# A change to a kernel

A Trainium2 kernel in raw Bass. Each change is traced through the code before it is run; then its result is given, and at the end why.

## The inputs

From the reference program:

~~~python
D_MODEL = 1024
BATCH = 1
SEQ = 512
DEPTH = 1
MEM_LEN = 256
A_HEADS = 8
A_HEAD_DIM = 64
A_WIDTH = A_HEADS * A_HEAD_DIM
MOBA_BLOCK = 256
MOBA_TOPK = 3
Q_BLOCK = 128
G_HEADS = 4
G_WIDTH = D_MODEL - A_WIDTH
G_HEAD_V = G_WIDTH // G_HEADS
G_KEY_WIDTH = G_WIDTH // 2
G_HEAD_K = G_KEY_WIDTH // G_HEADS
G_GATE_RANK = 16
G_GATE_NORM = 16.0
G_CHUNK = 64
MIX_WIDTH = A_WIDTH + G_WIDTH
IN_SPLITS = (A_WIDTH, A_WIDTH, A_WIDTH, G_KEY_WIDTH, G_KEY_WIDTH, G_WIDTH, G_GATE_RANK, G_WIDTH)
IN_COLS = 3 * A_WIDTH + 2 * G_KEY_WIDTH + G_WIDTH + G_GATE_RANK + G_WIDTH
X_HEADS = 4
X_HEAD_DIM = D_MODEL // X_HEADS
D_FF = 4 * D_MODEL
RP_BUCKETS = 32
RP_MAX_DIST = 128
EPS = 1e-6
GMLP_WIDTH = 512
GMLP_GROUPS = 4
GMLP_GROUP_DIM = GMLP_WIDTH // GMLP_GROUPS
CHUNK = 128
ATTN_PATTERNS = ((128, 1), (512, 4), (2048, 16))
N_ATTN_GROUPS = len(ATTN_PATTERNS)
HEADS_PER_GROUP = 4
HEAD_DIM = 128
ATTN_GROUP_WIDTH = HEADS_PER_GROUP * HEAD_DIM
ROPE_DIM = HEAD_DIM // 4
def setup_inputs(seed=0):
    out = dict(first_inputs(seed))
    for name, value in second_inputs(seed + 1).items():
        if name != "x":
            out[name + "_2"] = value
    return out
def setup_inputs(seed=0):
    import zlib
    import numpy as np
    out = dict(_drawn_inputs(seed))
    spreads = {}
    factors = {'norm_xattn': 8.0,
     'norm_mem': 6.001,
     'b_gate_2': 8.0,
     'ln_v_bias_2': 5.854,
     'norm_mlp': 3.855}
    for name, (base, spread) in spreads.items():
        noise = np.random.default_rng([zlib.crc32(name.encode()), seed]).standard_normal(out[name].shape)
        drawn = base * np.exp(spread * noise) if base else spread * noise
        out[name] = __import__('jax').numpy.asarray(drawn.astype(out[name].dtype))
    for name, factor in factors.items():
        out[name] = (out[name] * factor).astype(out[name].dtype)
    return out
~~~

## The kernel

This version passes the check below. Parts that the changes do not touch are left out, as marked.

~~~python
import math
from contextlib import ExitStack
from itertools import chain
import numpy as np
import concourse.bass as bass
from concourse import mybir
F32 = mybir.dt.float32
F32R = mybir.dt.float32r
I32 = mybir.dt.int32
ACT = mybir.ActivationFunctionType
ALU = mybir.AluOpType
AX = mybir.AxisListType
P = 128
T = 512
TT = T // P
# ... lines 16 to 25 left out
B_HEADS, B_DIM = 4, 128
PATTERNS = 3
RADIUS = 64
# ... lines 29 to 85 left out
        self.kind, self.banks, self.fill = kind, banks, fill
        self.n, self.h, self.p = n, h, p
        self.out, self.major, self.src, self.dst = out, major, src, dst
        self.rows, self.half, self.bank, self.blk, self.mid = rows, half, bank, blk, mid
        self.first, self.splits = first, splits
        self.ready, self.qk_ready, self.after = ready, qk_ready, after
# ... lines 92 to 97 left out
        self.part, self.sum_a, self.sq = part, sum_a, sq
# ... lines 99 to 104 left out
class Schedule:
# ... lines 106 to 112 left out
        self.mine, self.coming = [], [self.unit(("first", t)) for t in range(4)]
# ... lines 114 to 130 left out
    def add(self, kind, banks=(), counts=(), **more):
        fields = dict(more)
        for name, n in dict(counts).items():
            fields[name] = self.count(name, n)
        st = Step(kind, list(banks), [self.fill(b) for b in banks], **fields)
        (self.items if self.body is None else self.body).append(st)
        return st
# ... lines 138 to 180 left out
        elif kind in UNITS:
# ... lines 182 to 185 left out
        self.before = (list(self.fills), dict(self.counts), self.group, self.n_units, self.n_raw, self.n_down)
# ... lines 187 to 218 left out
    def bank_steps(self, out, major, src, rows=KC, banks=4, halves=1, ready=None, blk=0, mid=None, dst=None, p=None,
# ... lines 220 to 222 left out
        self.mine = self.coming
# ... lines 224 to 229 left out
        for i in range(steps):
# ... lines 231 to 258 left out
            counts = {"up": {"sq": 1}, "mix": {"yg": 1}, "merge": {"hi": 1, "merged": 1}, "rope": {"packed": 1}, "vx": {"hi": 1}}.get(out, {})
            together_at = (i % 2 == 1) if pairs else i == steps - 1
            halves_ready = halved if i == steps - 1 else None
            st = self.add("gemm", [bank], counts, out=out, major=major, src=src, rows=rows, half=half,
                          first=(b == 0), splits=splits, splits_lo=splits_lo, units=[self.placed(u) for u in self.mine],
                          ready=ready if i == (1 if pairs else steps - 1 if fused else 0) else None, bank=bank, nth=b, halved=halves_ready, blk=blk, mid=mid, dst=dst, p=p,
                          after=after, part=self.count("lo_a", 0))
# ... lines 266 to 290 left out
    def products(self, dst, first=False, last=False):
        g = self.group
        self.group += 1
        self.mine = self.coming
        self.coming = self.units_of(g + 1)
        if self.body is not None and self.group == self.before[2] + 4:
            for u, slot in zip(self.coming, self.again):
                u.slot = slot
        place = {u.slot: j for j, u in enumerate(self.mine)}
# ... lines 300 to 307 left out
        for j in range(7):
# ... lines 309 to 316 left out
            yield self.add("product", banks, n=j, dst=dst, first=first, last=last, splits=splits,
                           units=[self.placed(self.mine[j])], held=held, of=ends, sum_a=sums, sq=squared)
        self.last_bank = bank + 1
def at(count, turn, plus=0):
    value, growth = count
    if turn is None or growth == 0:
        return value + plus
    assert value + plus > 0
# ... lines 325 to 331 stand in the diff
WINDOW = 2 * P
BAND_PLACES = [(0, RADIUS, WINDOW - RADIUS), (1, 0, WINDOW), (2, 0, WINDOW), (3, 0, WINDOW - RADIUS)]
PAIRS = [(j, i) for i in range(TT) for j in range(i)]
def make_schedule():
    s = Schedule()
# ... lines 337 to 341 left out
    def scale_rms(src, tt, at_):
        if at_ == "evac":
            at_ = ready()
        return s.add("scale_rms", src=src, n=tt, ready=at_)
    def scale_by(src, tt):
        st = s.add("scale", counts={"rstd": 1, "xn": 1}, src=src, n=tt)
        if tt == 0:
            s.scaled = st.xn
    def scale(src, tt, at_):
        scale_rms(src, tt, at_)
        scale_by(src, tt)
    def transposed(tiles, gains, dst, src, of=None):
        chunks = [4, 5, 6, 7, 0, 1, 2, 3] if src == "mix" else list(range(KC))
        st = s.add("turn", range(KC), {"hi": KC}, tiles=tiles, gains=gains, dst=dst, src=src, chunks=chunks,
                   ready=all_out() if src == "mix" else None, of=of)
# ... lines 357 to 369 left out
        st = s.add("moments", (), {"rstd": 1}, mode=mode, n=tt, yg=yg, mean=s.added["mix" if mode == "mix" else (mode, tt)])
# ... lines 371 to 374 left out
        st = s.add("apply", (), counts, mode=mode, n=tt, chunks=halves, rstd=[s.rstd_at[mode, tt], 0],
                   made=None if from_psum else [s.gained[mode, tt], 0], ready=s.gained[mode, tt] if from_psum else None)
# ... lines 377 to 381 left out
        st = s.add("again", (), {"rstd": 1, "sq_sum": 2}, n=tt, xrows=s.applied[tt], mean=s.added["again", tt])
        s.rstd_at["again", tt] = st.rstd[0]
    def gain(tt):
        st = s.add("gain", (), {"xn": 2}, n=tt, rstd=[s.rstd_at["again", tt], 0])
        s.scaled_at[tt] = st.xn
    def turn2(mode, tt):
        b = 4 + tt % 2 * 2
        st = s.add("turn2", (b, b + 1), mode=mode, n=tt, xn=s.scaled_at[tt])
        s.turned[tt] = st
        return filled_by(st)
# ... lines 392 to 407 left out
    def filled_by(st):
        return [(b, f, 1) for b, f in zip(st.banks, st.fill)]
    def run_mlp(dst, after_last, last):
        def up(after=None):
            s.gemm("up", "T", "act", pairs=True, dst=dst, after=after)
# ... lines 413 to 417 left out
        up()
        down(first=True)
        up()
        down()
        s.begin_loop((CHUNKS - 4) // 2)
        for _ in range(2):
            up()
            down()
        s.end_loop()
        up()
        for st in s.products(dst, last=True):
            pass
        after_last(filled_by(st))
        last(s.bank_steps("add", "tok", "act", rows=4, halves=2, dst=dst, by_tile=True, after=filled_by(st)))
# ... lines 432 to 476 left out
        st = s.add("mem_turn", banks, {"hi": len(chunks)}, chunks=chunks, xn=s.scaled)
# ... lines 478 to 520 left out
    st = s.add("og_turn", (4, 5, 6, 7), {"hi": 4})
# ... lines 522 to 528 left out
    def qk_split(h, evicted, earlier=None):
        s.add("qk_split", h=h, ready=evicted, of=earlier)
    def qk(banks, h, evicted=None):
        st = s.add("ca_qk", banks, {"smax": 1, "nmax": 1}, h=h, rstd=x_rstd)
        if evicted is not None:
# ... lines 534 to 551 left out
    pv = [s.add("ca_pv", (6, 7), {"hi": 2}, h=0, ready=filled_by(t[0]))]
# ... lines 553 to 555 left out
    xo = s.ahead(s.bank_steps("add", "tok", "mid", dst="x", blk=0, in_parts=True))
    def xo_part(h):
        s.add("part", of=xo, n=h, ready=filled_by(pv[h]))
        s.add("split", splits=[s.split_of(s.coming[h], s.early_free)])
    qk((6, 7), 2, first_done[2:4])
    pv.append(s.add("ca_pv", (4, 5), {"hi": 2}, h=1, ready=filled_by(t[1])))
# ... lines 562 to 566 left out
    pv.append(s.add("ca_pv", (6, 7), {"hi": 2}, h=2, ready=filled_by(t[2])))
    pv.append(s.add("ca_pv", (4, 5), {"hi": 2}, h=3, ready=filled_by(t[3])))
# ... lines 569 to 571 left out
    tile_by_tile(s.bank_steps("add", "tok", "mid", dst="x", blk=1), lambda tt: scale("x", tt, "evac"))
# ... lines 573 to 609 left out
    s.gemm("up", "T", "act", ready=act_ready, pairs=True)
    run_mlp("x", lambda taken: s.add("load2", ready=taken), first_end)
    go(s.project0, 16)
    for p in range(PATTERNS):
        s.gemm("v2", "tok", "act", p=p)
        v_ready, mine = ready(), roped[0]
# ... lines 616 to 618 left out
        qk = s.add("bt_qk", qk_banks(0), {"smax": 1}, h=0, p=p, roped=mine)
        for h in range(B_HEADS):
            go(steps, 1)
            t = s.add("bt_t", t_banks, h=h, p=p, ready=filled_by(qk))
            early = p > 0 and h + 1 < B_HEADS
            if early:
                qk = s.add("bt_qk", qk_banks(h + 1), {"smax": 1}, h=h + 1, p=p, roped=mine)
# ... lines 626 to 632 stand in the diff
        if p + 1 == PATTERNS:
            v_done, steps = ready(), s.bank_steps("u", "T", "act")
            go(steps, 1)
            s.add("bt_pv", (7,), h=h, p=p, ready=filled_by(t))
# ... lines 637 to 650 left out
    s.add("ybsplit", counts={"hi": 1}, ready=filled_by(ya))
    for n in range(2, 4):
        s.gemm("gate", "T", "act", blk=n)
    s.gemm("bra", "T", "mid", rows=4, halves=2, mid=0, ready=filled_by(ya))
# ... lines 655 to 662 left out
    for tt in range(TT):
        st = next(steps)
        s.gained["mix", tt] = filled_by(first[tt]) + filled_by(st)
# ... lines 666 to 685 left out
    s.gemm("up", "T", "act", pairs=True, halved=turned_at[2] + turned_at[3], of=of)
# ... lines 687 to 701 left out
def two_blocks(nc, a, out):
    s = make_schedule()
    with ExitStack() as ctx:
        def sem(name):
            return ctx.enter_context(nc.semaphore(name))
        slab_bytes = 212800 + 8 * 1024
        base = -(-nc.sbuf_base // 64) * 64
        ctx.enter_context(nc.sbuf_tensor("slab", [P, slab_bytes], mybir.dt.uint8, align_bytes=64))
# ... lines 710 to 736 left out
        ident = const("ident", [P])
# ... lines 738 to 759 left out
        own = const("own", [P])
# ... lines 761 to 820 left out
        top_, low_ = slice(0, 2 * P), slice(2 * P, T)
# ... lines 822 to 828 left out
        n_band, n_own = TT * WINDOW, len(OWN) * P
        p_band = [slot(f"p_band{n}", 4, [n_band], n * 4 * n_band) for n in range(2)]
        p_own = [slot(f"p_own{n}", 4, [n_own], n * 4 * n_own) for n in range(2)]
        p_b = lambda st: (p_band if st.p == 0 else p_own)[st.h % 2]
        pt_band, pt_own = slot("pt_band", 4, [n_band], 8 * n_band), slot("pt_own", 4, [n_own], 8 * n_own)
        pt_b = lambda st: pt_band if st.p == 0 else pt_own
        v_b = slot("v_b", 3, [TT, 4 * P])
        u_b = [slot(f"u_b{p}", (0, 5, 1)[p], [B_HEADS, T]) for p in range(PATTERNS)]
# ... lines 837 to 845 left out
        psum = ctx.enter_context(nc.psum_tensor("banks", [P, 8, 512], F32))
        bias_dram = nc.dram_tensor("bias_dram", [A_HEADS, REL], F32).ap()
        skew_dram = nc.dram_tensor("skew_dram", [A_HEADS, P, REL], F32).ap()
        stat_dram = nc.dram_tensor("stat_dram", [PATTERNS, T, B_HEADS * 2], F32).ap()
        share_dram = nc.dram_tensor("share_dram", [PATTERNS, T * B_HEADS], F32).ap()
        bank_done = [sem(f"bank_done{b}") for b in range(8)]
        bank_free = [sem(f"bank_free{b}") for b in range(8)]
# ... lines 853 to 864 left out
        x_rows = sem("x_rows")
        x_in = [sem(f"x_in{tt}") for tt in range(TT)]
        mem_in, cols_in, ident_in, const_in, glr_in, table_in = (
            sem(n) for n in ("mem_in", "cols_in", "ident_in", "const_in", "glr_in", "table_in"))
        glr_hi, glr_lo, gate_abs, gate_log, cum_made = (sem(n) for n in ("glr_hi", "glr_lo", "gate_abs", "gate_log", "cum_made"))
# ... lines 870 to 875 stand in the diff
        qk_hi, qk_lo = sem("qk_hi"), sem("qk_lo")
        smax, shares_made, row_scored = sem("smax"), sem("shares_made"), sem("row_scored")
        px_made = sem("px_made")
        bias_out, skew_out, near_in = sem("bias_out"), sem("skew_out"), sem("near_in")
# ... lines 880 to 948 left out
        def copies_of(st):
# ... lines 950 to 958 left out
                return va[:, b, :], full, 1.0, b != 1
            if st.out == "qa":
                return qa[:, b, :], full, A_DIM ** -0.5, b % 2 == 0
            if st.out == "ka":
# ... lines 963 to 969 stand in the diff
            return BAND if p == 0 else OWN
        block = ctx.enter_context(nc.Block())
        @block.sync
        def _(sp):
            for tt in range(TT):
                sp.dma_start(x[:, tt, :], a["x"][P * tt:P * tt + P, :]).then_inc(x_in[tt], 16)
                if tt == 1:
                    sp.dma_start(ident[:], a["ident"]).then_inc(ident_in, 16)
# ... lines 978 to 980 left out
            def load(kind, slot, tile, free, turn):
                wait(sp, lo_w, at(free, turn))
                t = at(tile, turn)
                src = a["weights"][t] if isinstance(t, int) else a["weights"][bass.ds(t, 1)].rearrange("o p w -> p (o w)")
                if kind == "raw":
                    sp.dma_start(w_raw[:, slot, :], src).then_inc(raw_in[slot], 16)
                else:
                    sp.dma_start(w_down[:, slot, :], src).then_inc(down_in[slot], 16)
# ... lines 989 to 1010 left out
            for tt in range(TT):
                for half in range(2):
                    cols_of = slice(512 * half, 512 * half + 512)
# ... lines 1014 to 1016 left out
        @block.tensor
        def _(pe):
# ... lines 1019 to 1028 left out
            def gemm(st, turn):
                if st.fused is None:
                    return
                if st.halved is not None:
# ... lines 1033 to 1038 left out
                for k in range(st.rows):
# ... lines 1040 to 1042 left out
                    if st.rows == 4 and st.out == "add" and st.first and st.half == 0 and k == 0:
                        pe.wait_ge(lo_a, at(st.part, turn))
                    if st.ready is not None:
# ... lines 1046 to 1054 left out
            def contract(st, k, tile, tokens=None):
                slot = st.units[tile][1]
                b, n = st.bank, st.nth
                if st.src == "mid":
                    m = k // 4 if st.mid is None else st.mid
                    act = (mid_hi[m][:, k % 4, :], mid_lo[m][:, k % 4, :])
                elif st.src == "memT":
# ... lines 1062 to 1100 left out
            def handle(st, turn):
# ... lines 1102 to 1109 left out
                elif k == "turn2":
                    src = h_tok if st.mode == "final" else y
# ... lines 1112 to 1129 left out
                elif k == "turn":
                    in_turn = lambda tt: (0, 1, 2, 4, 5, 6, 7, 3) if tt == 0 else range(KC)
                    for n, tt in [(n, tt) for tt in range(st.tiles) for n in in_turn(tt)]:
# ... lines 1133 to 1139 left out
                        if n == 0 and st.of in (None, "opening"):
                            pe.wait_ge(xn_made, at(st.src, turn, tt + 1))
# ... lines 1142 to 1167 left out
                elif k == "level":
# ... lines 1169 to 1181 left out
                    else:
                        for half in range(2):
                            for kind in range(2):
                                begin(SIDE[2 * half + kind], st.fill[2 * half + kind], turn)
                            for n in range(4):
                                tt, pair = 2 * half + n // 2, n % 2
                                for kind in range(2):
                                    rows, b = slice(64 * kind, 64 * kind + 64), SIDE[2 * half + kind]
# ... lines 1190 to 1193 left out
                elif k == "k_turn":
                    pe.wait_ge(far_made, 2)
                    for n in range(2 * (TT - 1)):
# ... lines 1197 to 1199 left out
                        mm = pe.transpose(psum[:, b, n % 4 * P:n % 4 * P + P], k_far[:, pair, j * P:j * P + P], ident[:])
# ... lines 1201 to 1212 left out
                elif k == "glaout":
                    for n in range(4):
                        begin(SIDE[n], st.fill[n], turn)
                    for i in range(TT):
                        b = SIDE[i]
                        for pair in range(2):
                            both = slice(2 * pair * P, 2 * pair * P + 2 * P)
# ... lines 1220 to 1227 left out
                elif k == "mem_turn":
                    pe.wait_ge(xn_made, at(st.xn, turn, MT))
                    for n, c in enumerate(st.chunks):
# ... lines 1231 to 1233 left out
                        for tt in range(MT):
                            mm = pe.transpose(psum[:, b, n % 2 * M + tt * P:n % 2 * M + tt * P + P], memn[:, tt, c * P:c * P + P], ident[:])
                        if n % 2 == 1:
                            mm.then_inc(bank_done[b], 1)
                elif k == "og_turn":
                    for c, b in enumerate(st.banks):
                        begin(b, st.fill[c], turn)
                        for tt in range(TT):
                            mm = pe.transpose(psum[:, b, tt * P:tt * P + P], sg[:, tt, c * P:c * P + P], ident[:])
                        mm.then_inc(bank_done[b], 1)
                elif k == "sa_qk":
                    for n, (head, i, bank, c0) in enumerate(SCORE_PLACES):
                        rows, b = slice(64 * head, 64 * head + 64), st.banks[bank]
# ... lines 1247 to 1250 left out
                        mm = pe.matmul(psum[:, b, c0:c0 + P * (i + 1)], qa[rows, st.n, i * P:i * P + P], ka[rows, st.n, 0:P * (i + 1)],
# ... lines 1252 to 1256 left out
                elif k == "sa_t":
                    for n in range(2 * len(CAUSAL)):
                        head, block = divmod(n, len(CAUSAL))
                        b = st.banks[n // 4]
                        if block == 0:
# ... lines 1262 to 1264 left out
                        mm = pe.transpose(psum[:, b, n % 4 * P:n % 4 * P + P], p_a[(2 * st.n + head) % 4][:, block * P:block * P + P], ident[:])
# ... lines 1266 to 1278 left out
                    mm.then_inc(bank_done[b], 1)
                elif k == "bt_t":
                    blocks, src = blocks_of(st.p), p_b(st)
                    wait_ready(pe, st.ready, turn)
                    for n in range(len(blocks)):
# ... lines 1284 to 1291 stand in the diff
                    pe.wait_ge(qk_lo, 2 * st.h + 2)
                    for n in range(2):
                        b = st.banks[n]
                        begin(b, st.fill[n], turn)
                        for tt in (2 * n, 2 * n + 1):
# ... lines 1297 to 1302 left out
                elif k == "ca_t":
                    pe.wait_ge(px_made, st.h + 1)
                    for mt in range(MT):
                        b = st.banks[mt]
                        begin(b, st.fill[mt], turn)
                        for tt in range(TT):
                            mm = pe.transpose(psum[:, b, tt * P:tt * P + P], p_x[st.h][:, tt, mt * P:mt * P + P], ident[:])
# ... lines 1310 to 1320 left out
                elif k == "bt_qk":
                    pe.wait_ge(roped, at(st.roped, turn, 1))
                    q_b, k_b = qk_b["q"][st.p], qk_b["k"][st.p]
                    if st.p == 0:
                        for i, lo, w in BAND_PLACES:
# ... lines 1326 to 1328 left out
                            c0, k0 = i % 2 * WINDOW + lo, i * P - RADIUS + lo
                            mm = pe.matmul(psum[:, b, c0:c0 + w], q_b[:, st.h, i * P:i * P + P], k_b[:, st.h, k0:k0 + w],
# ... lines 1331 to 1338 left out
                                           k_b[:, st.h, i * P:i * P + P], start=True, stop=True)
                        mm.then_inc(bank_done[b], 1)
                elif k == "bt_pv":
                    for b, fill in zip(st.banks, st.fill):
                        begin(b, fill, turn)
# ... lines 1344 to 1362 stand in the diff
                        mm.then_inc(bank_done[7], 1)
                elif k == "spatial":
                    pe.wait_ge(ws_in, 32)
                    pe.wait_ge(vn_made, TT)
                    for g in range(4):
# ... lines 1368 to 1373 left out
        @block.scalar
        def _(act):
# ... lines 1376 to 1380 left out
            def split(st, turn):
                for n, slot, kind, raw, load, free in st.splits:
# ... lines 1383 to 1391 left out
                    act.activation(w_hi[:, slot, :], landed(kind, raw), ACT.Copy).then_inc(hi_w, 1)
            def part_hi(st, j, turn):
                if part_sums[j]:
                    act.wait_ge(sum_a, at(st.sum_a, turn, part_sums[j]))
                act.activation(a_hi[:, j], parts[j], ACT.Copy).then_inc(hi_a, 1)
# ... lines 1397 to 1401 left out
            def gemm(st, turn):
                if st.out != "up" or st.nth < TT - 1:
                    split(st, turn)
                b = st.bank
                filled = lambda: wait(act, bank_done[b], at(st.fill[0], turn, 1))
                plain = copies_of(st)
# ... lines 1408 to 1413 stand in the diff
                elif st.out == "rg":
                    filled()
                    act.activation(sg[:, b, :], psum[:, b, :], ACT.Sigmoid).then_inc(sig_made, 1)
                    if b == TT - 1:
                        tables()
                elif st.out == "mix":
                    filled()
# ... lines 1421 to 1424 left out
                elif st.out == "up":
                    filled()
                    wait(act, lo_a, at(st.part, turn))
# ... lines 1428 to 1430 left out
                elif st.out == "rope":
                    filled()
                    if b == 0 and st.after is not None:
                        act.wait_ge(roped, at(st.after, turn, 1))
                    act.activation(pack[ROPE_DIM * b:ROPE_DIM * b + ROPE_DIM, :], psum[0:ROPE_DIM, b, :], ACT.Copy
                                   ).then_inc(packed, 1)
                elif st.out == "u":
                    filled()
                    act.activation(ut[:, b, :], psum[:, b, :], ACT.Gelu_apprx_tanh).then_inc(bank_free[b], 1)
                elif st.out == "v":
                    filled()
                    act.activation(vt[:, b, :], psum[:, b, :], ACT.Gelu_apprx_tanh).then_inc(bank_free[b], 1)
                elif st.out == "gate":
                    filled()
# ... lines 1445 to 1452 left out
                elif st.out == "merge":
                    act.wait_ge(merged, at(st.merged, turn, 1))
                    act.activation(act_hi[:, 4 * st.half + b, :], gate[st.half][:, b, :], ACT.Copy).then_inc(hi_made, 1)
            def handle(st, turn):
                k = st.kind
                if k == "start":
                    split(st, turn)
                    if st.n == 1:
                        act.wait_ge(glr_in, 16)
                        act.wait_ge(pad_made, 2)
                        act.activation(g_both[:, :, 0:G_RANK], g_raw[:], ACT.Copy).then_inc(glr_hi, 1)
                        act.activation(g_both[:, :, 2 * G_RANK:3 * G_RANK], g_raw[:], ACT.Copy).then_inc(glr_hi, 1)
# ... lines 1465 to 1476 left out
                elif k == "whole":
                    act.wait_ge(sq_made, at(st.sq, turn))
                    act.wait_ge(lo_a, at(st.held, turn))
                    for c in range(4):
                        act.activation(act_hi[:, c, :], sq[:, c, :], ACT.Copy).then_inc(hi_a, 1)
# ... lines 1482 to 1487 left out
                elif k == "scale_rms":
                    src, junk = (mem, memn) if st.src == "mem" else (x, y)
# ... lines 1490 to 1496 left out
                    then(act.activation(junk[:, tt, :], src[:, tt, :], ACT.Square, accum_out=sumsq[:, tt:tt + 1]))
                    rms(slice(tt, tt + 1), D, rstd_made)
                elif k == "rms_x":
                    for tt in range(TT):
                        then(act.activation(waste[:, 0, :], x[:, tt, :], ACT.Square, accum_out=sumsq[:, tt:tt + 1]))
                    rms(slice(0, TT), D, rstd_made)
                elif k == "square":
                    tt, part = st.n, slice(512 * st.half, 512 * st.half + 512)
# ... lines 1505 to 1530 left out
                elif k == "again":
                    tt = st.n
                    halves = [sumsq[:, tt:tt + 1], sumsq[:, 12 + tt:13 + tt]]
                    for half in range(2):
                        act.wait_ge(x_rows, at(st.xrows, turn, half + 1))
                        part = slice(512 * half, 512 * half + 512)
# ... lines 1537 to 1542 left out
                elif k == "turned":
# ... lines 1544 to 1546 left out
                    act.activation(act_hi[:, 4 * g:4 * g + 4, st.n * P:st.n * P + P], psum[:, b, :].rearrange("q (c t) -> q c t", c=4),
                                   ACT.Copy).then_inc(hi_made, 1)
                elif k == "turn":
                    act.wait_ge(cols_in, 16)
                    for n_c, c in enumerate(st.chunks):
                        b, n = n_c, P * st.tiles
                        wait(act, bank_done[b], at(st.fill[n_c], turn, 1))
                        act.activation(act_hi[:, c, :], psum[:, b, 0:n], ACT.Copy, scale=col(st.gains[c], c)).then_inc(hi_made, 1)
# ... lines 1555 to 1576 left out
                elif k == "k_turn":
                    b = st.banks[0]
                    act.wait_ge(bank_done[b], at(st.fill[0], turn, 1))
                    act.activation(k_tok[:, 0:2].rearrange("q j p d -> q (j p d)"), psum[:, b, :], ACT.Copy).then_inc(bank_free[b], 1)
# ... lines 1581 to 1588 left out
                elif k == "mem_turn":
                    act.wait_ge(cols_in, 16)
                    for n, c in enumerate(st.chunks):
                        b = st.banks[n // 2]
                        act.wait_ge(bank_done[b], at(st.fill[n // 2], turn, 1))
                        act.activation(mem_hi[:, c, :], psum[:, b, n % 2 * M:n % 2 * M + M], ACT.Copy, scale=col("norm_mem", c)).then_inc(hi_made, 1)
                elif k == "og_turn":
                    for c, b in enumerate(st.banks):
                        act.wait_ge(bank_done[b], at(st.fill[c], turn, 1))
                    for c, b in enumerate(st.banks):
                        act.activation(mid_hi[1][:, c, :], psum[:, b, :], ACT.Copy, scale=col("g_norm")).then_inc(hi_made, 1)
                elif k == "sa_qk":
                    for head, i, bank, c0, upto in ((0, 3, 0, 0, 1), (1, 3, 2, 0, 2), (0, 2, 1, 0, 4), (0, 0, 1, 3 * P, 4),
# ... lines 1602 to 1606 left out
                        if i == 3 or c0 > 0:
                            ins.then_inc(bank_free[b], 1)
                elif k == "sa_t":
                    for g, b in enumerate(st.banks):
                        act.wait_ge(bank_done[b], at(st.fill[g], turn, 1))
                        act.activation(pt_a[:, 512 * g:512 * g + 512], psum[:, b, :], ACT.Copy).then_inc(bank_free[b], 1)
                elif k == "sa_out":
                    act.wait_ge(bank_done[2], at(st.of.fill[0], turn, 1))
                    act.activation(mid_hi[0][:, st.n, :], psum[:, 2, :], ACT.Copy).then_inc(hi_made, 1)
                elif k == "bt_t":
                    dst = pt_b(st)
                    n = len(blocks_of(st.p))
                    for part in range((n + 3) // 4):
                        w, b = min(4, n - 4 * part) * P, st.banks[part]
                        act.wait_ge(bank_done[b], at(st.fill[part], turn, 1))
                        act.activation(dst[:, 4 * part * P:4 * part * P + w], psum[:, b, 0:w], ACT.Copy).then_inc(bank_free[b], 1)
                elif k == "qk_split":
                    mine = slice(2 * st.h, 2 * st.h + 2)
                    wait_ready(act, st.ready, turn)
                    if st.of is not None:
                        act.wait_ge(bank_done[st.of.banks[1]], at(st.of.fill[1], turn, 1))
                    act.activation(qx_hi[:], qx[:, mine, :], ACT.Copy).then_inc(qk_hi, 1)
                    act.activation(kx_hi[:], kx[:, mine, :], ACT.Copy).then_inc(qk_hi, 1)
# ... lines 1630 to 1637 left out
                elif k == "ca_t":
                    for mt, b in enumerate(st.banks):
                        act.wait_ge(bank_done[b], at(st.fill[mt], turn, 1))
                        act.activation(pt_x[st.h][:, mt, :], psum[:, b, :], ACT.Copy).then_inc(hi_made, 1)
                elif k == "ca_pv":
                    for e in range(2):
                        b, c = st.banks[e], 2 * st.h + e
                        act.wait_ge(bank_done[b], at(st.fill[e], turn, 1))
                        act.activation(mid_hi[c // 4][:, c % 4, :], psum[:, b, :], ACT.Copy).then_inc(hi_made, 1)
                elif k == "bt_qk":
                    act.wait_ge(smax, at(st.smax, turn, 1))
                    for i in range(TT):
                        if st.p == 0:
                            _, lo, w = BAND_PLACES[i]
                            b, c0, p0, ends = st.banks[i // 2], i % 2 * WINDOW + lo, i * WINDOW + lo, i % 2 == 1
                        else:
                            b, c0, p0, w, ends = st.banks[0], i * P, i * P, P, i == TT - 1
                        ins = act.activation(p_b(st)[:, p0:p0 + w], psum[:, b, c0:c0 + w], ACT.Exp,
# ... lines 1656 to 1659 left out
                elif k == "bt_pv":
                    act.wait_ge(bank_done[7], at(st.fill[-1], turn, 1))
                    act.activation(natural(u_b[st.p][:, st.h, :], st.p), per_pattern(psum[:, 7, :], st.p), ACT.Copy
# ... lines 1663 to 1671 left out
                elif k == "ya":
                    act.wait_ge(merged, at(st.merged, turn, 1))
                    act.activation(mid_hi[0][:, st.n, :], ya_sum[:, st.n % 2, :], ACT.Copy).then_inc(hi_made, 1)
                elif k == "ybsplit":
                    act.wait_ge(yb_sum, 1)
                    wait_ready(act, st.ready, turn)
                    act.activation(mid_hi[1][:], u_b[0][:], ACT.Copy).then_inc(hi_made, 1)
# ... lines 1679 to 1681 left out
        @block.vector
        def _(dve):
# ... lines 1684 to 1693 left out
            def gemm(st, turn):
                late = st.out == "merge" or st.out == "up" and st.nth == TT - 1
                if not late:
                    split(st, turn)
                b = st.bank
                filled = lambda: wait(dve, bank_done[b], at(st.fill[0], turn, 1))
                plain = copies_of(st)
# ... lines 1701 to 1706 stand in the diff
                    dve.tensor_tensor(vx_lo[:, b, part], psum[:, b, :], vx_hi[:, b, part], ALU.subtract).then_inc(bank_free[b], 1)
                elif st.out == "rg":
                    dve.wait_ge(sig_made, b + 1)
                    dve.tensor_tensor(sg[:, b, :], psum[:, b, :], sg[:, b, :], ALU.mult).then_inc(bank_free[b], 1)
                elif st.out == "add":
                    filled()
# ... lines 1713 to 1718 left out
                    part = dst[:, st.nth, col0:col0 + 512]
                    dve.tensor_tensor(part, psum[:, b, :], part, ALU.add).then_inc(bank_free[b], 1)
                elif st.out == "up":
# ... lines 1722 to 1728 left out
                elif st.out == "mix":
                    dve.wait_ge(row_in, 16 * 4)
                    dve.wait_ge(sq_mix, at(st.yg, turn, 1))
                    cols_of = slice(512 * st.blk, 512 * st.blk + 512)
                    dve.tensor_tensor(h_tok[:, st.nth, cols_of], psum[:, b, :], row[:, cols_of], ALU.mult).then_inc(bank_free[b], 1)
                elif st.out == "bra":
                    filled()
                    g = gate[st.half][:, b, :]
                    dve.tensor_tensor(g, psum[:, b, :], g, ALU.mult).then_inc(bank_free[b], 1)
                elif st.out == "merge":
                    filled()
# ... lines 1740 to 1746 left out
            def qk_low(h):
                mine = slice(2 * h, 2 * h + 2)
                dve.wait_ge(qk_hi, 2 * h + 1)
                dve.tensor_tensor(qx_lo[:, mine, :], qx[:, mine, :], qx_hi[:], ALU.subtract).then_inc(qk_lo, 1)
                dve.wait_ge(qk_hi, 2 * h + 2)
                dve.tensor_tensor(kx_lo[:, mine, :], kx[:, mine, :], kx_hi[:], ALU.subtract).then_inc(qk_lo, 1)
            def handle(st, turn):
                k = st.kind
                if k == "start":
                    split(st, turn)
                    if st.n == 1:
                        dve.wait_ge(glr_hi, 2)
                        for n in range(2):
                            hi, lo = (slice(k * G_RANK, k * G_RANK + G_RANK) for k in (2 * n, 2 * n + 1))
# ... lines 1761 to 1765 left out
                elif k == "product":
# ... lines 1767 to 1770 left out
                    for t, b in enumerate(st.banks):
                        dve.wait_ge(bank_done[b], at(st.fill[t], turn, 1))
                        rows, cols = INTO[st.n]
                        part = dst[:, 2 * rows + t, 512 * cols:512 * cols + 512]
                        if st.first and st.dst == "y" and st.n in OPENS:
                            dve.tensor_copy(part, psum[:, b, :]).then_inc(bank_free[b], 1)
                        else:
                            dve.tensor_tensor(part, psum[:, b, :], part, ALU.add).then_inc(bank_free[b], 1)
# ... lines 1779 to 1783 left out
                elif k == "scale":
                    src, dst = (mem, memn) if st.src == "mem" else (x, y)
                    tt = st.n
                    dve.wait_ge(rstd_made, at(st.rstd, turn, 1))
                    dve.tensor_scalar(dst[:, tt, :], src[:, tt, :], rstd[:, tt:tt + 1], None, ALU.mult).then_inc(xn_made, 1)
# ... lines 1789 to 1793 left out
                elif k == "square" and st.half == 1:
                    wait_ready(dve, st.ready, turn)
                    dve.wait_ge(row_in, 16 * st.row_n)
                    src = x if st.mode == "final" else y
                    dve.tensor_tensor(gained[st.mode][:, st.n, 512:D], src[:, st.n, 512:D], row[:, 512:D], ALU.mult).then_inc(xg_last, 1)
                    dve.wait_ge(xg_last, at(st.made, turn, 1))
                elif k == "apply":
# ... lines 1801 to 1810 left out
                    elif st.mode == "mix":
                        dve.wait_ge(x_rows, TT)
                        for half in range(2):
                            part = slice(512 * half, 512 * half + 512)
# ... lines 1815 to 1817 left out
                    else:
                        for half in st.chunks:
                            part = slice(512 * half, 512 * half + 512)
# ... lines 1821 to 1827 left out
                elif k == "gain":
# ... lines 1829 to 1831 left out
                    for half in range(2):
                        part = slice(512 * half, 512 * half + 512)
                        dve.scalar_tensor_tensor(y[:, tt, part], x[:, tt, part], rstd[:, 4 + tt:5 + tt], row3[:, part], ALU.mult, ALU.mult
                                                 ).then_inc(xn_made, 1)
                elif k == "lowered":
# ... lines 1837 to 1839 left out
                    part = (slice(None), slice(4 * g, 4 * g + 4), slice(st.n * P, st.n * P + P))
# ... lines 1841 to 1853 left out
                elif k == "gate":
# ... lines 1855 to 1862 left out
                    for pair in range(2):
                        for tt in range(TT):
                            part = slice(tt * P, tt * P + P)
# ... lines 1866 to 1893 left out
                elif k == "farprep":
                    dve.wait_ge(cum_made, 2)
                    for pair in range(2):
                        for tt in range(TT):
                            part = slice(tt * P, tt * P + P)
# ... lines 1899 to 1925 left out
                elif k == "glaout":
# ... lines 1927 to 1931 left out
                    for i in range(TT):
# ... lines 1933 to 1935 left out
                        for h in range(G_HEADS):
                            part = sg[:, i, h * P:h * P + P]
                            ins = dve.scalar_tensor_tensor(part, psum[:, SIDE[i], h * P:h * P + P], rstd[:, 4 * i + h:4 * i + h + 1], part,
# ... lines 1939 to 1954 left out
                elif k == "sa_qk":
                    if st.n == 0:
                        dve.wait_ge(near_in, 16)
                    for head, i, bank, c0 in ((0, 3, 0, 0), (1, 3, 2, 0), (0, 2, 1, 0), (0, 0, 1, 3 * P), (1, 2, 3, 0), (1, 0, 3, 3 * P)):
                        b, end, h = st.banks[bank], c0 + P * (i + 1), 2 * st.n + head
# ... lines 1960 to 1962 left out
                        dve.tensor_reduce(nmax[:, h, i:i + 1], psum[:, b, c0:end], AX.X, ALU.max, negate=True).then_inc(smax, 1)
                    b, both = st.banks[4], slice(2 * st.n, 2 * st.n + 2)
# ... lines 1965 to 1968 left out
                elif k == "sa_scale":
                    both = slice(2 * st.n, 2 * st.n + 2)
                    wait_ready(dve, st.ready, turn)
                    then(dve.reciprocal(rden[:, both, :], den[:, both, :]))
                    for h in (2 * st.n, 2 * st.n + 1):
                        for i in range(TT):
                            n = CAUSAL.index((i, 0))
                            part = p_a[h % 4][:, n * P:(n + i + 1) * P]
                            ins = dve.tensor_scalar(part, part, rden[:, h, i:i + 1], None, ALU.mult)
# ... lines 1978 to 2008 left out
                elif k == "rope":
# ... lines 2010 to 2016 left out
                    for h in range(B_HEADS):
                        rows = slice(ROPE_DIM * h, ROPE_DIM * h + ROPE_DIM)
                        ins = dve.tensor_tensor(per_pattern(qk_b[st.dst][st.p][0:ROPE_DIM, h, :], st.p), natural(pack[rows, :], st.p),
                                                natural(turned[rows, :], st.p), ALU.add)
                    ins.then_inc(roped, 1)
# ... lines 2022 to 2027 stand in the diff
                            dve.wait_ge(bank_done[b], at(st.fill[i // 2], turn, 1))
                            rows = psum[:, b, c0:c0 + w]
                            then(dve.tensor_tensor(rows, rows, band[:, P - RADIUS + lo:P - RADIUS + lo + w], ALU.add))
                            ins = dve.tensor_reduce(mden[:, st.p, i, st.h, 0:1], rows, AX.X, ALU.max, negate=True)
                    else:
                        b = st.banks[0]
                        dve.wait_ge(bank_done[b], at(st.fill[0], turn, 1))
                        v = psum[:, b, :].rearrange("q (t k) -> q t k", t=TT)
                        mask = band[:, P:2 * P] if st.p == 1 else own[:]
                        then(dve.tensor_tensor(v, v, over(mask, TT), ALU.add))
# ... lines 2038 to 2048 stand in the diff
                    then(dve.tensor_tensor(least[:], low[:, 0], low[:, 1], ALU.min))
                    then(dve.tensor_tensor(least[:], least[:], low[:, 2], ALU.min))
                    for p in range(PATTERNS):
                        ins = dve.tensor_tensor(ex[:, p], least[:], low[:, p], ALU.subtract)
# ... lines 2053 to 2063 left out
                elif k == "ybsum":
                    wait_ready(dve, st.ready, turn)
                    for p in (1, 2):
                        dve.wait_ge(wide_in[p], 16)
                        then(dve.tensor_tensor(u_b[p][:], u_b[p][:], wide[p][:].rearrange("q t h -> q h t"), ALU.mult))
                    then(dve.tensor_tensor(u_b[1][:], u_b[1][:], u_b[2][:], ALU.add))
                    dve.wait_ge(yb_first, 1)
                    dve.tensor_tensor(u_b[0][:], u_b[0][:], u_b[1][:], ALU.add).then_inc(yb_sum, 1)
# ... lines 2072 to 2095 left out
                elif k == "ybsplit":
                    dve.wait_ge(hi_made, at(st.hi, turn, 1))
                    dve.tensor_tensor(mid_lo[1][:], u_b[0][:], mid_hi[1][:], ALU.subtract).then_inc(yb_split, 1)
            walk(dve, handle)
        @block.gpsimd
        def _(pool):
# ... lines 2102 to 2107 left out
            def load_row(parts):
                for name, c0, n in parts:
                    pool.dma_start(row[:, c0:c0 + n], a[name].partition_broadcast(P)).then_inc(row_in, 16)
            pool.dma_start(table[0:RP_BUCKETS, :], a["table"]).then_inc(table_in, 16)
            pool.dma_start(bucket[0:RP_BUCKETS, :], a["bucket"]).then_inc(table_in, 16)
            def handle(st, turn):
                k = st.kind
                if k == "tsum":
                    if st.ready is not None:
# ... lines 2117 to 2173 left out
                elif k == "load2":
# ... lines 2175 to 2179 left out
                    pool.dma_start(own[:], a["own"]).then_inc(b2_in, 16)
                    pool.dma_start(ws_t[:], a["w_spatial_t"]).then_inc(ws_in, 16)
                    pool.dma_start(bs_row[:].rearrange("q g t -> q (g t)"), a["b_spatial_2"].partition_broadcast(P)).then_inc(ws_in, 16)
                elif k == "square" and st.half == 0 and (st.mode, st.n) != ("last", TT - 1):
                    wait_ready(pool, st.ready, turn)
                    pool.wait_ge(row_in, 16 * st.row_n)
                    src = x if st.mode == "final" else y
                    pool.tensor_tensor(gained[st.mode][:, st.n, 0:512], src[:, st.n, 0:512], row[:, 0:512], ALU.mult).then_inc(xg_first, 1)
# ... lines 2188 to 2210 left out
                elif k == "ybsum":
                    pool.wait_ge(wide_in[0], 16)
                    wait_ready(pool, st.ready, turn)
                    pool.tensor_tensor(u_b[0][:], u_b[0][:], wide[0][:].rearrange("q t h -> q h t"), ALU.mult).then_inc(yb_first, 1)
                elif k == "stats":
                    wait_ready(pool, st.ready, turn)
                    src, dst = mden[:, st.p].rearrange("q t h s -> q t (h s)"), stat_dram[st.p]
                    if st.p == 0:
                        pool.dma_start(dst.rearrange("(t q) v -> q t v", t=TT), src).then_inc(stat_out, 16)
                    else:
                        pool.dma_start(dst.rearrange("(m r) v -> m r v", r=4), src).then_inc(stat_out, 16)
# ... lines 2222 to 2275 left out
def lay_out(inputs):
# ... lines 2277 to 2280 left out
    for name, r0, rows, c0, n in GROUPS:
# ... lines 2282 to 2290 left out
    up = inputs["w_gate_up"][0]
# ... lines 2292 to 2309 left out
~~~

## The check

Each version is built for the chip and then run in the instruction-level simulator with its race detector on. The run must end, and the outputs must be finite and agree with the reference within bounds. A version can fail by a data race, a semaphore race, a deadlock, NaN or inf, wrong values, a read of memory that it has not written, or a refusal by the build. The simulator fills memory that was never written with NaN and refuses most reads of bytes that still belong to an earlier tile.

## Change 1, to the kernel above

~~~diff
--- before.py
+++ after.py
@@ -325,7 +325,7 @@
     return turn * growth + (value + plus)
 SIDE = (4, 5, 6, 7)
 CAUSAL = [(i, k) for i in range(TT) for k in range(i + 1)]
-BAND = [(n // 2, (n + 1) // 2) for n in range(2 * TT - 1)]
+BAND = [(n // 2, (n + 1) // 2 % TT) for n in range(2 * TT)]
 OWN = [(i, i) for i in range(TT)]
 SCORES = (3, 4, 5, 6, 7)
 SCORE_PLACES = [(0, 3, 0, 0), (1, 3, 2, 0), (0, 2, 1, 0), (1, 2, 3, 0), (0, 1, 4, 0), (1, 0, 3, 3 * P), (0, 0, 1, 3 * P), (1, 1, 4, 2 * P)]
@@ -626,7 +626,7 @@
             if p + 1 < PATTERNS:
                 go(steps, 1)
             if p + 1 < PATTERNS or h + 1 < B_HEADS:
-                s.add("bt_pv", (6, 7) if p == 0 else (7,), h=h, p=p, ready=filled_by(t) + (v_ready if h == 0 else []))
+                s.add("bt_pv", (7,), h=h, p=p, ready=filled_by(t) + (v_ready if h == 0 else []))
             if not early and h + 1 < B_HEADS:
                 qk = s.add("bt_qk", qk_banks(h + 1), {"smax": 1}, h=h + 1, p=p, roped=mine)
         go(steps, 16)
@@ -870,6 +870,7 @@
         pad_made, lev_diff, lev_exp, lev_made, far_exp, far_made, far_diff, own_clear = (
             sem(n) for n in ("pad_made", "lev_diff", "lev_exp", "lev_made", "far_exp", "far_made", "far_diff", "own_clear"))
         state_zero = sem("state_zero")
+        v_half = sem("v_half")
         sq_g, ss_g, rstd_g = sem("sq_g"), sem("ss_g"), sem("rstd_g")
         sig_made = sem("sig_made")
         max_x = sem("max_x")
@@ -963,7 +964,7 @@
                 return ka[:, b, :], full, 1.0, b % 2 == 0
             if st.out == "qx":
                 return qx[:, 4 * st.blk + b, :], full, X_DIM ** -0.5, b % 2 == 0
-            if st.out == "v2":
+            if st.out == "v2" and st.p > 0:
                 return v_b[:, b, :], full, 1.0, b % 2 == 0
             return None
         def blocks_of(p):
@@ -1284,8 +1285,7 @@
                         b = st.banks[n // 4]
                         if n % 4 == 0:
                             begin(b, st.fill[n // 4], turn)
-                        c0 = n * P + (RADIUS if st.p == 0 else 0)
-                        mm = pe.transpose(psum[:, b, n % 4 * P:n % 4 * P + P], src[:, c0:c0 + P], ident[:])
+                        mm = pe.transpose(psum[:, b, n % 4 * P:n % 4 * P + P], src[:, n * P:n * P + P], ident[:])
                         if n % 4 == 3 or n == len(blocks) - 1:
                             mm.then_inc(bank_done[b], 1)
                 elif k == "ca_qk":
@@ -1344,19 +1344,11 @@
                     wait_ready(pe, st.ready, turn)
                     mine = slice(st.h * P, st.h * P + P)
                     if st.p == 0:
-                        lower, upper = (psum[:, b, :] for b in st.banks)
-                        low, up = slice(0, RADIUS), slice(RADIUS, P)
-                        block = lambda n: pt_band[:, n * P:n * P + P]
-                        for i in range(TT):
-                            out_i = slice(i * P, i * P + P)
-                            own = pe.matmul(lower[:, out_i], v_b[low, i, mine], block(2 * i)[low], start=True, stop=(i == TT - 1))
-                            pe.matmul(upper[:, out_i], v_b[up, i, mine], block(2 * i)[up], start=True, stop=(i == 0))
-                            if i + 1 < TT:
-                                pe.matmul(lower[:, out_i], v_b[low, i + 1, mine], block(2 * i + 1)[low], start=False, stop=True)
-                            if i > 0:
-                                earlier = pe.matmul(upper[:, out_i], v_b[up, i - 1, mine], block(2 * i - 1)[up], start=False, stop=True)
-                        own.then_inc(bank_done[st.banks[0]], 1)
-                        earlier.then_inc(bank_done[st.banks[1]], 1)
+                        for i, j in BAND:
+                            n = 2 * i + (i != j)
+                            mm = pe.matmul(psum[:, 7, i * P:i * P + P], v_b[:, j, mine], pt_band[:, n * P:n * P + P],
+                                           start=(i == j), stop=(i != j))
+                        mm.then_inc(bank_done[7], 1)
                     else:
                         for i in range(TT):
                             mm = pe.matmul(psum[:, 7, i * P:i * P + P], v_b[:, i, mine], pt_own[:, i * P:i * P + P], start=True, stop=True)
@@ -1408,6 +1400,9 @@
                 if plain is not None and plain[3]:
                     filled()
                     act.activation(plain[0], plain[1], ACT.Copy, scale=plain[2]).then_inc(bank_free[b], 1)
+                elif st.out == "v2":
+                    filled()
+                    act.activation(v_b[RADIUS:P, b, :], psum[0:RADIUS, b, :], ACT.Copy).then_inc(v_half, 1)
                 elif st.out == "vx":
                     filled()
                     act.activation(vx_hi[:, b, 512 * st.blk:512 * st.blk + 512], psum[:, b, :], ACT.Copy).then_inc(hi_made, 1)
@@ -1701,6 +1696,9 @@
                 if plain is not None and not plain[3]:
                     filled()
                     dve.tensor_scalar(plain[0], plain[1], plain[2], None, ALU.mult).then_inc(bank_free[b], 1)
+                elif st.out == "v2" and plain is None:
+                    dve.wait_ge(v_half, b + 1)
+                    dve.tensor_copy(v_b[0:RADIUS, (b + 1) % TT, :], psum[RADIUS:P, b, :]).then_inc(bank_free[b], 1)
                 elif st.out == "vx":
                     part = slice(512 * st.blk, 512 * st.blk + 512)
                     dve.wait_ge(hi_made, at(st.hi, turn, 1))
@@ -2022,6 +2020,9 @@
                 elif k == "bt_qk":
                     if st.p == 0 and st.h == 0:
                         dve.wait_ge(x_rows, TT)
+                    if st.p == 0 and st.h < 2:
+                        dve.memset(p_b(st)[:, 0:RADIUS], 0.0)
+                        dve.memset(p_b(st)[:, n_band - RADIUS:n_band], 0.0)
                     if st.p == 0:
                         for i, lo, w in BAND_PLACES:
                             b, c0 = st.banks[i // 2], i % 2 * WINDOW + lo
@@ -2038,11 +2039,6 @@
                         ins = dve.tensor_reduce(mden[:, st.p, :, st.h, 0], v, AX.X, ALU.max, negate=True)
                     then(ins)
                     dve.tensor_scalar(nbias[:, st.h, :], mden[:, st.p, :, st.h, 0], B_DIM ** -0.5, None, ALU.mult).then_inc(smax, 1)
-                elif k == "bt_pv" and st.p == 0:
-                    dve.wait_ge(bank_done[6], at(st.fill[0], turn, 1))
-                    dve.wait_ge(bank_free[7], at(st.fill[1], turn, 1))
-                    part = u_b[0][:, st.h, :]
-                    dve.tensor_tensor(part, psum[:, 6, :], part, ALU.add).then_inc(bank_free[6], 1)
                 elif k == "joint":
                     dve.wait_ge(nat_in, 16)
                     low, d_ = nat[:, :, :, :, 0], nat[:, :, :, :, 1]
~~~

### Trace

1. The diff, hunk by hunk.
   - `BAND`: from 7 to 8 (query tile, key block) pairs, with `% TT` wrapping the last block index.
   - `bt_pv` at p == 0: banks (6, 7) become (7,).
   - `v_half`: a new semaphore.
   - `copies_of`: "v2" returns a plain copy only for `st.p > 0`.
   - PE `bt_t`: source column is now `n * P`, without the RADIUS offset.
   - PE `bt_pv`, p == 0: half-height matmuls into two banks become full-height pairs into bank 7.
   - ACT `gemm`: new arm `elif st.out == "v2":` writes `v_b[RADIUS:P, b, :]` and increments `v_half`.
   - DVE `gemm`: new arm `elif st.out == "v2" and plain is None:` writes `v_b[0:RADIUS, (b + 1) % TT, :]` and frees the bank.
   - DVE `bt_qk`: memsets of the first and last 64 columns of `p_b(st)` for h < 2.
   - DVE `bt_pv`: the add of bank 6 into `u_b[0]` is removed.

2. `BAND` by hand gives (0,0), (0,1), (1,1), (1,2), (2,2), (2,3), (3,3), (3,0). With `n = 2 * i + (i != j)`, these are n = 0..7. `p_band` puts tile i at column 256i, covering keys 128i-64 to 128i+191. Block 2i therefore holds keys 128i-64..128i+63, and block 2i+1 holds 128i+64..128i+191.

3. Does the shifted `v_b` match at p == 0? ACT puts keys 128b..128b+63 at partitions 64..127 of block b. DVE puts keys 128b+64..128b+127 at partitions 0..63 of block b+1. Block j thus holds keys 128j-64..128j+63, as blocks 2i (j = i) and 2i+1 (j = i+1) need. For b = 3 the destination wraps to block 0, partitions 0..63: keys 448..511. Pair (3,0) reads those as its lower half. Its upper half holds keys 0..63, which meet columns 960..1023 of `p_band`, set to zero. Pair (0,0) meets keys 448..511 with columns 0..63, also zero. The arithmetic agrees.

4. Do the zeros survive and arrive in time? h = 0 and 1 cover both `p_band` buffers. ACT's exp writes start at `i * WINDOW + lo`: columns 64..255 for i = 0 and 768..959 for i = 3, so the edges stay untouched for h = 2 and 3. The memsets precede DVE's `.then_inc(smax, 1)` in a queue that the Trainium skill's VectorE page describes as draining each op before the next. ACT waits on `smax`, and PE's transpose waits through `filled_by(qk)`. At h = 0 the memset also follows `dve.wait_ge(x_rows, TT)`. The earlier tenants of slot 4 are in lines left out.

5. `bt_t` with 8 blocks: n = 3 and n = 7 each increment one of two banks. ACT's loop runs `(8 + 3) // 4` = 2 parts, each of width 512, filling `pt_band` to column 1024, which is exactly `n_band`. No extent is exceeded.

6. Accumulation in bank 7: `start=(i == j)` clears the bank's written-bits, then the second matmul of the same tile adds before the next tile starts. The PSUM page warns about two groups open at once in a bank. Here each group closes before the next start, and cleared bits leave finished data in place.

7. The removed DVE block carried waits on `bank_done[6]` and `bank_free[7]` and the release of bank 6. The step no longer fills bank 6, and fills are counted by `self.fill(b)` over the listed banks, so no release is owed. ACT's `st.fill[-1]` remains bank 7's fill, and its copy now holds the whole sum.

8. `v2` at p == 0 through the queues: `plain` is None on both engines. ACT waits on `bank_done[b]`, reads `psum[0:64, b]` and raises `v_half` to b + 1. DVE waits for `v_half` at b + 1, reads `psum[64:128, b]` and increments `bank_free[b]` once. The two reads of one bank are ordered, and the bank is released after both. The partition shifts start at 0 and 64, and `psum[0:ROPE_DIM, b, :]` into `pack` already shifts partitions on ACT.

9. What do the same arms do at p == 1? `copies_of` returns `v_b[:, b, :], full, 1.0, b % 2 == 0`. At b = 0, `plain[3]` is True: ACT takes its first arm and copies the bank. DVE fails `not plain[3]`, then fails `plain is None`, so it does nothing. That trip is right.

10. At p == 1, b = 1, `plain` is not None and `plain[3]` is False. ACT's test `if plain is not None and plain[3]:` fails, and control reaches `elif st.out == "v2":`. This arm has no `plain is None`, unlike its DVE counterpart. ACT runs `filled()` and then copies `psum[0:RADIUS, 1, :]` into `v_b[RADIUS:P, 1, :]`. DVE takes `if plain is not None and not plain[3]:`, runs its own `filled()`, and writes all of `v_b[:, 1, :]` from `psum[:, 1, :]`.

11. Does anything order the two? Both wait only on the same fill of `bank_done[1]`. ACT's increment goes to `v_half`, which DVE awaits only in the p == 0 arm; DVE's goes to `bank_free[1]`, which ACT does not await here. So both engines write `v_b[64:128, 1, :]` unordered. Both also read PSUM bank 1, partitions 0..63, which the PSUM page counts as a collision even between reads. In addition, `bank_free[1]` no longer covers ACT's read, so PE may refill the bank under it.

12. The trip repeats at b = 3, and again for p == 2. `v_half` reaches 4 in p == 0 and 8 by the end, but its only waits ask for 1 to 4 during p == 0, before these extra increments. That leaves no wait to be satisfied wrongly and no hang.

13. If ACT lands last, keys 64..127 of block 1 are replaced by keys 0..63 of that tile, giving wrong values. That depends on timing, whereas the missing order is present on every schedule and is met at the first odd bank of the second pattern. The p == 0 rearrangement itself holds together. The forecast is a data race between ACT and DVE on `v_b` and PSUM bank 1.

Verdict before the run: it fails with a data race (chance of passing: 3 in 100).

### Result

The version failed with a data race.

~~~text
PsumBankConflict: PSUM bank conflict (core 0): Activation READ(banks) and the earlier DVE READ(banks) both use PSUM bank 1, partitions 0-31, and nothing orders them: the earlier instruction is DVE instruction #733 and engine Activation is only synchronized with DVE instructions through #722.
Prior Instruction I-12751 : DVE TensorScalarPtr wait:S[bank_done1]>=39 out=[dt.float32@v_b_167_set+512:[[2048, 128], [1, 512]]] in=[dt.float32@banks_set+512:[[4096, 128], [1, 512]], 1] op0=AluOpType.mult reverse0=False op1=AluOpType.bypass reverse1=False apply_transpose=False is_tensor_scalar_addr=False is_scalar_tensor_tensor=False is_tensor_tensor_scan=False negate_second_output=False  update:S[bank_free1]++1
Current Instruction I-10103 : ACT Activation wait:S[bank_done1]>=39 out=[dt.float32@v_b_167_set+131584:[[2048, 64], [1, 512]]] in=[dt.float32@banks_set+512:[[4096, 64], [1, 512]], 0, 1, 0] func=ActivationFunctionType.Copy  update:S[v_half]++1
~~~

## Trying a fix

Steps 10 and 11 found this. ACT's `elif st.out == "v2":` lacks `plain is None`, so at b = 1 ACT reads bank 1 into `v_b` from partition 64 (`v_half`), beside DVE's read #733; both wait only for `bank_done1` >= 39. The arm must be confined to the shifted pattern.

~~~diff
--- before.py
+++ after.py
@@ -1401,5 +1401,5 @@
                     filled()
                     act.activation(plain[0], plain[1], ACT.Copy, scale=plain[2]).then_inc(bank_free[b], 1)
-                elif st.out == "v2":
+                elif st.out == "v2" and plain is None:
                     filled()
                     act.activation(v_b[RADIUS:P, b, :], psum[0:RADIUS, b, :], ACT.Copy).then_inc(v_half, 1)
~~~

With the test added, ACT does nothing for odd banks at p = 1 and 2, so DVE alone reads and frees them, as in the passing kernel. At p = 0 `plain` is None on both engines, and `v_half` still reaches the 4 that DVE awaits. The remaining risk is a fault that the first one hid: the edge memsets on slot 4 may meet an earlier tenant whose last use lies in left-out lines, or the p = 0 waits may be too few. Chance of passing: 77 in 100.

The patched version passed the check.

The pass confirms that `and plain is None` removes ACT's unordered access; the patched version was not run on a chip. It cures the fault: ACT's stray copies are gone and no wait is added. It gives up no part of the change and no needed overlap. DVE's matching arm already carries the test, and the printed code shows no other place to mend. The forecast's risks on slot 4 and the p = 0 waits did not show.

## Why change 1 failed

The deciding rule stands in the Trainium skill's PSUM page: two engines on one bank and quadrant must be ordered, reads included. That page measures `PSUM_COLLISION` and wrong data for colliding reads, so an overlap of these reads could give wrong data on a chip; this kernel was not run on one. Before the change ACT had no `v2` arm beyond the plain copy, so odd banks were DVE's alone.

The trace in hindsight. Steps 10 and 11 decided it, and both hold.

Step 4 is incomplete where it says the VectorE page "describes as draining each op before the next": that page does say so, but adds that the DRAIN is not a data-visibility fence and that a next op that is not held starts earlier. It does not affect the finding.

Step 12's count holds: 4 + 2 + 2 = 8 increments of `v_half`. The message does not name p; p == 1 is likely, being first.

The patched version keeps the shifted blocks, zero edges and bank 7 accumulation, and its pass agrees with steps 2 to 8.

To carry over. When a special case is added as an `elif` behind a test that also picks the engine, run it on both engines for every pattern and both bank parities: the branch not taken on one engine must not fall into the new arm while the other engine does the work, unless both are meant to run and are ordered.
